# A change to a kernel

A Trainium2 kernel in raw Bass. Each change is traced through the code before it is run; then its result is given, and at the end why.

## The inputs

From the reference program:

~~~python
D_MODEL = 1024
BATCH = 1
SEQ = 128
DEPTH = 2
DEC_BATCH = 1
DEC_SEQ = 256
PAST_LEN = 128
GRID_W = 64
HEAD_DIM = 64
ATTN_SCALE = HEAD_DIM ** -0.5
H_A = 4
W_A = H_A * HEAD_DIM
RET_CHUNK = 64
GN_EPS = 1e-5
H_B = 6
KV_B = 2
W_B = H_B * HEAD_DIM
KV_W_B = KV_B * HEAD_DIM
WINDOW = 128
BAND_BLOCK = 128
ROPE_BASE = 10000.0
H_C = 6
W_C = H_C * HEAD_DIM
NA_ROWS = 8
NA_COLS = 16
NA_QBLK = 16
NA_KCOLS = 32
MIX_WIDTH = W_A + W_B + W_C
SPLIT_POINTS = (W_A, 2 * W_A, 3 * W_A, 4 * W_A, 4 * W_A + W_B, 4 * W_A + W_B + KV_W_B,
                4 * W_A + W_B + 2 * KV_W_B, 4 * W_A + W_B + 2 * KV_W_B + W_C,
                4 * W_A + W_B + 2 * KV_W_B + 2 * W_C)
IN_WIDTH = 4 * W_A + W_B + 2 * KV_W_B + 3 * W_C
N_EXPERTS = 64
TOP_K = 6
N_GROUPS = 8
TOPK_GROUPS = 4
D_EXPERT = 256
D_SHARED = 256
ROUTE_SCALE = 2.5
MOE_BLOCK = 128
ALPHA = (2 * DEPTH) ** 0.25
BETA = (8 * DEPTH) ** -0.25
LN_EPS = 1e-5
NEG_INF = -1e30
~~~

The reference program's inputs, by name, type and shape:

~~~text
x_prompt: float32 [1, 128, 1024]
x_sample: float32 [1, 256, 1024]
state_ret_fwd: float32 [1, 2, 4, 64, 64]
state_ret_bwd: float32 [1, 2, 4, 64, 64]
cache_win_k: float32 [1, 2, 2, 128, 64]
cache_win_v: float32 [1, 2, 2, 128, 64]
cache_na_k: float32 [1, 2, 6, 128, 64]
cache_na_v: float32 [1, 2, 6, 128, 64]
c: float32 [1, 1024]
c_ctx: float32 [1024]
w_in: float32 [2, 1024, 2816]
w_out: float32 [2, 1024, 1024]
ret_decay_fwd: float32 [2, 4]
ret_decay_bwd: float32 [2, 4]
ret_gn_g: float32 [2, 256]
ret_gn_b: float32 [2, 256]
win_sink: float32 [2, 6]
na_rpb: float32 [2, 6, 15, 31]
w_mod: float32 [2, 1024, 6144]
b_mod: float32 [2, 6144]
ln1_g: float32 [2, 1024]
ln1_b: float32 [2, 1024]
ln2_g: float32 [2, 1024]
ln2_b: float32 [2, 1024]
w_router: float32 [2, 1024, 64]
b_router: float32 [2, 64]
w_expert_gu: float32 [2, 64, 1024, 512]
w_expert_down: float32 [2, 64, 256, 1024]
w_shared_gu: float32 [2, 1024, 512]
w_shared_down: float32 [2, 256, 1024]
~~~

## The kernel

This version passes the check below. Parts that the changes do not touch are left out, as marked.

~~~python
import numpy as np
import concourse.bass as bass
from concourse import mybir
from contextlib import ExitStack
F32 = mybir.dt.float32
I32 = mybir.dt.int32
ALU = mybir.AluOpType
ACT = mybir.ActivationFunctionType
AX = mybir.AxisListType
P = 128
DM = 1024
KD = DM // P
DEPTH = 2
TILES = 3
TOK = TILES * P
HD = 64
CH = 512
W_IN = 2816
QA, KA, VA, GA, QB, KB, VB, QC, KC, VC = 0, 256, 512, 768, 1024, 1408, 1536, 1664, 2048, 2432
H_A, H_B, H_C = 4, 6, 6
SCALE = HD ** -0.5
ALPHA = float((2 * DEPTH) ** 0.25)
EPS = 1e-5
NEG = -1e30
BIG = 3.0e38
MARK = -3.0e38
E = 64
TOPK = 6
F = 256
ROUTE_SCALE = 2.5
FAR = 4096
NG = 4
ND = 2
UN = 4
MODC = 6 * DM // CH
INC = (W_IN + CH - 1) // CH
OUTC = DM // CH
CHUNKS = MODC + INC + OUTC + 1
NROW = 17
LN_ROW, SMALL_ROW = 12, 16
SINK, DEC = 64, 70
CONSTS = {}
def constants():
# ... lines 44 to 46 left out
    def put(name, a):
        a = np.broadcast_to(a, (P, a.shape[1])).astype(np.float32)
        CONSTS[name] = (sum(x.shape[1] for x in parts), a.shape[1])
        parts.append(a)
# ... lines 51 to 79 left out
    put("empty", np.tile([1.0 * FAR, 1.0 * FAR, 0.0], E)[None, :])
    return np.ascontiguousarray(np.concatenate(parts, 1))
NCONST = constants().shape[1] - 3 * E
def psum_groups():
    names = [("mod", n) for n in range(MODC)] + [("small",), ("gn",)]
    names += [("m", 0, c, f, w) for c in range(2) for f in range(2) for w in range(2)]
    names += [("xT", 0, t, g) for t in range(TILES) for g in range(2)]
    names += [("h", n, t) for n in range(INC) for t in range(TILES)]
    names += [("qkT", b) for b in range(15)] + [("kctxT", 0), ("kctxT", 1)]
    for h in range(H_A):
        names += [("sA", h, 0), ("sA", h, 1)]
    names += [("oA", h) for h in range(H_A)] + [("state",)]
    for g in range(12 + 1):
        if g < 12:
            names += [("s", g, i) for i in range(3)]
        if g:
            names += [("pT", g - 1, i) for i in range(3)] + [("pv", g - 1)]
    names += [("yT", b) for b in range(8)]
    names += [("b", 0, r, f) for r in range(4) for f in range(2)]
    names += [("y", n, t) for n in range(OUTC) for t in range(TILES)]
    names += [("m", 1, c, f, w) for c in range(2) for f in range(2) for w in range(2)]
    names += [("b", 1, r, f) for r in range(4) for f in range(2)]
    names += [("xT", 1, t, g) for t in range(TILES) for g in range(2)]
    names += [("logit",), ("pos",)]
    names += [("sgu", t) for t in range(TILES)]
    for t in range(TILES):
        names += [("shT", t), ("sy", t, 0), ("sy", t, 1)]
    uses = [0] * 8
    out = {}
    for n, name in enumerate(names):
        out[name] = (n % 8, uses[n % 8])
        uses[n % 8] += 1
    return out, names, uses
def build(nc, a, o):
    groups, order, bank_uses = psum_groups()
    soft = [(m, t, h) for t in range(TILES) for m in "BC" for h in (0, 3)]
    with ExitStack() as ctx:
        def sb(name, cols, dt=F32, rows=P):
            return ctx.enter_context(nc.sbuf_tensor(name, [rows, cols], dt))
        scratch_x = nc.dram_tensor("scratch_x", (TOK, DM), F32, kind="Internal").ap()
        scratch_y = nc.dram_tensor("scratch_y", (TOK * TOPK, DM), F32, kind="Internal").ap()
        slots = nc.dram_tensor("slots", (TOK * E, 3), F32, kind="Internal").ap()
        ring = [sb(f"ring{i}", KD * CH) for i in range(NG)]
        x = sb("x", TILES * DM)[:].rearrange("p (t d) -> p t d", t=TILES)
        cst = sb("cst", NCONST)
        xmT = sb("xmT", KD * TOK)[:].rearrange("p (k t) -> p k t", k=KD)
        rows = sb("rows", DM)
        condT = sb("condT", KD * 2)[:].rearrange("p (k c) -> p k c", c=2)
        cmisc = sb("cmisc", 512)
        A = sb("arena_a", TILES * W_IN + 15 * TOK)
        B = sb("arena_b", 12200)
        psum = [ctx.enter_context(nc.psum_tensor(f"bank{i}", [P, 512], F32)) for i in range(8)]
        def const(name):
            at, n = CONSTS[name]
            return cst[:, at:at + n]
        class Carve:
            def __init__(self, base, at=0):
                self.base, self.at = base, at
            def __call__(self, n):
                self.at += n
                assert self.at <= self.base.shape[1], self.at
                return self.base[:, self.at - n:self.at]
        c = Carve(A)
        xm = c(TILES * DM).rearrange("p (t d) -> p t d", t=TILES)
        raw, bmod, stage0, stage1 = c(DM), c(DM), c(CH), c(CH)
        stage = [stage0, stage1]
        cond = c(P)
        c = Carve(A)
        h = c(TILES * W_IN).rearrange("p (t d) -> p t d", t=TILES)
        qkT = c(15 * TOK).rearrange("p (b t) -> p b t", b=15)
        c = Carve(A, TILES * DM)
        xg = [c(DM), c(DM)]
        xgT = c(DM).rearrange("p (k t) -> p k t", k=KD)
        ys = [c(DM), c(DM)]
        hid, sgate = c(F), c(F)
        hT = [c(F).rearrange("p (k t) -> p k t", k=2) for _ in range(2)]
        table = c(TILES * E * 3).rearrange("p (t e v) -> p t e v", t=TILES, e=E)
        shT = c(2 * P).rearrange("p (k t) -> p k t", k=2)
        wr = c(KD * E).rearrange("p (k e) -> p k e", k=KD)
        sg_s, hid_s = [c(F) for _ in range(TILES)], [c(F) for _ in range(2)]
        c = Carve(B)
        nab = c(H_C * 256).rearrange("p (h k) -> p h k", h=H_C)
        prob = c(3 * TOK).rearrange("p (i k) -> p i k", i=3)
        probT = c(3 * TOK).rearrange("p (i k) -> p i k", i=3)
        kctx = c(10 * HD)
        kctxT = c(5 * P).rearrange("p (b k) -> p b k", b=5)
        vctx = c(8 * HD).rearrange("p (h d) -> p h d", h=8)
        s0 = c(4 * HD).rearrange("p (r g d) -> p r g d", r=2, g=2)
        gn = c(2 * 256)
        decay_f, decay_b = c(TOK), c(TOK)
# ... lines 170 to 172 left out
        kz = c(2 * 256).rearrange("p (r h d) -> p r h d", r=2, h=H_A)
        oA = c(TILES * 256).rearrange("p (t h d) -> p t h d", t=TILES, h=H_A)
        tmp = c(TILES * 256)
        ksw = c(TILES * P).rearrange("p (t d) -> p t d", t=TILES)
        stout = c(512)
        c = Carve(B)
        down = [c(2 * DM).rearrange("p (k n) -> p k n", k=2) for _ in range(ND)]
        gateb = c(2 * DM).rearrange("p (c d) -> p c d", c=2)
        lnb = c(2 * DM).rearrange("p (r d) -> p r d", r=2)
        score = c(TILES * E).rearrange("p (t e) -> p t e", t=TILES)
        sel = c(TILES * 66).rearrange("p (t e) -> p t e", t=TILES)
        sel2 = c(TILES * 66).rearrange("p (t e) -> p t e", t=TILES)
        grp = c(TILES * 12).rearrange("p (t e) -> p t e", t=TILES)
        grp2 = c(TILES * 12).rearrange("p (t e) -> p t e", t=TILES)
        top = c(24 * 8).rearrange("p (g e) -> p g e", g=24)
        top8 = c(TILES * 8).rearrange("p (t e) -> p t e", t=TILES)
        mask = c(TILES * E).rearrange("p (t e) -> p t e", t=TILES)
        posm = c(TILES * E).rearrange("p (t e) -> p t e", t=TILES)
        rank = c(TILES * E).rearrange("p (t e) -> p t e", t=TILES)
        wsum = c(8)
        counts = c(E)
        entry = c(TILES * TOPK * 3).rearrange("p (j v) -> p j v", v=3)
        of_rank = c(TILES * TOPK * E).rearrange("p (t k e) -> p t k e", t=TILES, k=TOPK)
        picked = c(TILES * TOPK * E).rearrange("p (t k e) -> p t k e", t=TILES, k=TOPK)
        place = c(TILES * TOPK)
        place_i = sb("place_i", TILES * TOPK, I32)
        most = sb("most", 2, I32)
        slot_idx = sb("slot_idx", 2 * (E + 2), I32)[:].rearrange("p (v e) -> p v e", v=2)
        slot_w = sb("slot_w", E)
        now_idx = [sb(f"now_idx{i}", 1, I32) for i in range(4)]
        c = Carve(cmisc)
        lg, dneg, small, zeta = c(8), c(8), c(80), c(8)
        mx, neg, den, sinkx, sinke, recip = c(36), c(36), c(36), c(36), c(36), c(36)
# ... lines 206 to 208 left out
        with ExitStack() as c0:
            cst_loaded, tokens_loaded, cond_loaded, cond_turned, cond_done, far_set = (
                c0.enter_context(nc.semaphore(n)) for n in
                ("cst_loaded", "tokens_loaded", "cond_loaded", "cond_turned", "cond_done", "far_set"))
            blk0 = c0.enter_context(nc.Block())
            @blk0.sync
            def _(sp):
                sp.dma_start(cst[:], a["consts"][:, 0:NCONST]).then_inc(cst_loaded, 16)
                sp.dma_start(x[:, 0, :], a["x_prompt"][0]).then_inc(tokens_loaded, 16)
                sp.dma_start(x[:, 1:3, :], a["x_sample"][0].rearrange("(t p) d -> p t d", p=P)).then_inc(tokens_loaded, 16)
                sp.dma_start(cond[0:KD, :], a["c_ctx"].rearrange("(k p) -> k p", p=P)).then_inc(cond_loaded, 16)
                sp.dma_start(cond[KD:2 * KD, :], a["c"][0].rearrange("(k p) -> k p", p=P)).then_inc(cond_loaded, 16)
                sp.wait_ge(cst_loaded, 16)
                sp.wait_ge(tokens_loaded, 32)
            @blk0.tensor
            def _(pe):
                pe.wait_ge(cst_loaded, 16)
                pe.wait_ge(cond_loaded, 32)
                pe.transpose(psum[0][:, 0:2 * KD], cond[0:2 * KD, :], const("ident")[0:2 * KD, 0:2 * KD]).then_inc(cond_turned, 1)
            @blk0.scalar
            def _(act):
                act.wait_ge(cond_turned, 1)
                act.activation(condT.rearrange("p k c -> p c k"), psum[0][:, 0:2 * KD].rearrange("p (c k) -> p c k", c=2),
                               ACT.Silu).then_inc(cond_done, 1)
                act.wait_ge(cond_done, 1)
            @blk0.gpsimd
            def _(pool):
                pool.memset(slot_idx[:, :, E:E + 2], FAR).then_inc(far_set, 1)
                pool.wait_ge(far_set, 1)
        with ExitStack() as lctx:
            l = lctx.enter_context(nc.Fori(0, DEPTH))
            def at_layer(name):
                return a[name][bass.ds(l, 1)]
            def of_layer(d, name):
                return d[name][0][bass.ds(l, 1)].rearrange("a h p d -> (a h) p d")
            layer_sems = []
            def sem(name):
                layer_sems.append(lctx.enter_context(nc.semaphore(name)))
                return layer_sems[-1]
# ... lines 248 to 269 left out
            most_ready, xg_zeroed = sem("most_ready"), sem("xg_zeroed")
            table_empty, entries_ready, entries_sent, table_loaded = (
                sem("table_empty"), sem("entries_ready"), sem("entries_sent"), sem("table_loaded"))
            ssilu_done, shid_ready, shT_ready = sem("ssilu_done"), sem("shid_ready"), sem("shT_ready")
            caches_stored, states_stored, experts_done = sem("caches_stored"), sem("states_stored"), sem("experts_done")
            back = [sem("rows_back0"), sem("rows_back1")]
            idx_seen = sem("idx_seen")
            def pass_sems(tag):
                return {n: sem(f"{n}_{tag}") for n in
                        ("slots_ready", "gathered0", "gathered1", "xT_full", "xT_ready",
                         "gu_full", "silu_done", "hid_ready", "hT_full", "hT_ready", "y_full", "ys_ready",
                         "scattered0", "scattered1", "ring_in0", "ring_in1", "ring_in2", "ring_in3", "down_in0",
                         "down_in1", "idx_set", "pass_done")}
            MAIN, OVER = pass_sems("main"), pass_sems("over")
            for i in range(NG):
                MAIN[f"ring_in{i}"] = ring_ready[i]
            for i in range(ND):
                MAIN[f"down_in{i}"] = down_ready[i]
            bctx = ExitStack()
            blk = bctx.enter_context(nc.Block())
            def done(eng, name):
                b, n = groups[name]
                eng.wait_ge(full[b], n + 1)
                return psum[b]
            def give(ins, name):
                ins.then_inc(free[groups[name][0]], 1)
            HG = [(n, t) for n in range(INC) for t in range(TILES)]
# ... lines 297 to 301 left out
            down_base = [1, 0]
            def ring_view(i):
                return ring[i][:].rearrange("p (k n) -> p k n", k=KD)
            @blk.sync
            def _(sp):
                last_use = ([("mod", i) for i in range(MODC)] + [("h", i, 2) for i in range(INC)] +
                            [("y", i, 2) for i in range(OUTC)] + [("sgu", 2)])
                def load_chunk(n, src, w=CH):
                    s = n % NG
                    if n >= NG:
                        done(sp, last_use[n - NG])
                    sp.dma_start(ring_view(s)[:, :, 0:w], src).then_inc(ring_ready[s], 16)
                def chunks(name):
                    return at_layer(name).rearrange("a (k p) n -> p (a k) n", p=P)
                for i in range(MODC):
                    load_chunk(i, chunks("w_mod")[:, :, CH * i:CH * i + CH])
                    if i == 1:
# ... lines 319 to 321 left out
                        for r, name in enumerate(("ln1_g", "ln1_b", "ln2_g", "ln2_b")):
                            sp.dma_start(rows[LN_ROW + r:LN_ROW + r + 1, :], at_layer(name)).then_inc(rows_loaded, 16)
                        at = 0
                        for name, w in (("ret_gn_g", 256), ("ret_gn_b", 256), ("b_router", E), ("win_sink", H_B),
                                        ("ret_decay_fwd", H_A), ("ret_decay_bwd", H_A)):
                            sp.dma_start(rows[SMALL_ROW:SMALL_ROW + 1, at:at + w], at_layer(name)).then_inc(rows_loaded, 16)
                            at += w
                    if i == 5:
                        at, n = CONSTS["empty"]
                        for t in range(TILES):
                            sp.dma_start(slots.rearrange("(t p e) v -> t p (e v)", p=P, e=E)[t], a["consts"][:, at:at + n]).then_inc(table_empty, 16)
                        kv = kctx.rearrange("p (h d) -> p h d", d=HD)
                        wk, nk = of_layer(a, "cache_win_k"), of_layer(a, "cache_na_k")
# ... lines 335 to 344 left out
                def load_bias(t):
                    rp = at_layer("na_rpb")
                    for rr in range(2):
                        r = 2 * t + 1 - rr
                        for hh in range(H_C):
                            src = bass.AP(rp.tensor, rp.offset + (hh * 15 * 31 + (7 - r) * 31 + 15 - 63), [[1, 64], [31, 4], [1, 64]])
                            sp.dma_start(nab[64 * rr:64 * rr + 64, hh, :].rearrange("p (r c) -> p r c", r=4), src).then_inc(bias_loaded, 16)
# ... lines 352 to 372 left out
                sp.dma_start(down[0], at_layer("w_shared_down").rearrange("a (k p) n -> p (a k) n", p=P)).then_inc(down_ready[0], 16)
                sp.dma_start(wr, at_layer("w_router").rearrange("a (k p) e -> p (a k) e", p=P)).then_inc(wr_loaded, 16)
                def expert_loads(S, q):
                    gu_v, dn_v = at_layer("w_expert_gu"), at_layer("w_expert_down")
                    b = q * E
                    def gu(i, e):
                        sp.dma_start(ring_view(i), gu_v[:, bass.ds(e, 1)].rearrange("a b (k p) n -> p (a b k) n", p=P)
                                     ).then_inc(S[f"ring_in{i}"], 16)
                    def dn(i, e):
                        sp.dma_start(down[i], dn_v[:, bass.ds(e, 1)].rearrange("a b (k p) n -> p (a b k) n", p=P)
                                     ).then_inc(S[f"down_in{i}"], 16)
                    for e in (1, 2, 3, 0):
                        if S is MAIN:
                            done(sp, last_use[max(n for n in range(CHUNKS) if n % NG == e)])
                        gu(e, e)
                        if e < ND:
                            if S is MAIN and e == 0:
                                done(sp, ("sy", 2, 1))
                            dn(e, e)
                    def turn_of_loads(it):
                        for i in range(UN):
                            sp.wait_ge(S["gu_full"], it * UN + (b + i - NG + 1))
                            gu(i, it * UN + i)
                            if isinstance(it, int) and i == 0:
                                continue
                            sp.wait_ge(S["y_full"], it * UN + (b + i - 4))
                            dn((i + 1) % ND, it * UN + (i - 3))
                    turn_of_loads(1)
                    with sp.Fori(2, E // UN) as it:
                        turn_of_loads(it)
                    for e in (E - 3, E - 2, E - 1):
                        sp.wait_ge(S["y_full"], b + e - 1)
                        dn(e % ND, e)
                sp.wait_ge(xm_ready, 2)
                sp.dma_start(scratch_x.rearrange("(t p) d -> p t d", p=P), xm).then_inc(xm_saved, 16)
                expert_loads(MAIN, 0)
                sp.wait_ge(most_ready, 1)
                with sp.If(sp.value_load(most[0:1, 0:1], min_val=0, max_val=TOK) > P):
                    sp.wait_ge(MAIN["pass_done"], 1)
                    expert_loads(OVER, 0)
                    sp.wait_ge(OVER["pass_done"], 1)
                    expert_loads(OVER, 1)
                    sp.nop()
                sp.wait_ge(experts_done, 1)
                for t in range(TILES):
# ... lines 418 to 420 left out
                    s = 2 * (t % 2)
                    sp.dma_start(ring[s][:].rearrange("p (k d) -> p k d", d=DM), src[:, 0:4, :]).then_inc(back[t % 2], 16)
                    sp.dma_start(ring[s + 1][:].rearrange("p (k d) -> p k d", d=DM)[:, 0:2, :], src[:, 4:6, :]).then_inc(back[t % 2], 16)
                for s in range(2):
                    sp.wait_ge(back[s], 64 - 32 * s)
            @blk.tensor
            def _(pe):
                turn = iter(order)
                ident, flip, ones, before = const("ident"), const("flip"), const("ones"), const("before")
                def begin(name):
                    assert next(turn) == name, name
                    b, n = groups[name]
                    if n > 0:
                        pe.wait_ge(free[b], n)
                    return psum[b]
                def end(ins, name):
                    ins.then_inc(full[groups[name][0]], 1)
                def chunk(n):
                    pe.wait_ge(ring_ready[n % NG], 16 * (n // NG + 1))
                    return ring_view(n % NG)
                def spread(name, row, c0, n, k=16):
                    bank = begin(name)
                    end(pe.matmul(bank[:, 0:n], ident[0:k, row:row + 1].to_broadcast([k, P]), rows[0:k, c0:c0 + n],
                                  start=True, stop=True), name)
                def spread_mod(which):
                    sc, sh = (mod_row["sc1"], mod_row["sh1"]) if which == 0 else (mod_row["sc2"], mod_row["sh2"])
                    for c_ in range(2):
                        for f in range(2):
                            spread(("m", which, c_, f, 0), sc + c_, CH * f, CH)
                            spread(("m", which, c_, f, 1), sh + c_, CH * f, CH)
                def spread_norm(which):
                    g = mod_row["g1"] if which == 0 else mod_row["g2"]
                    for r, row in enumerate((g, g + 1, LN_ROW + 2 * which, LN_ROW + 2 * which + 1)):
                        for f in range(2):
                            spread(("b", which, r, f), row, CH * f, CH)
                def turn_x(which):
                    for t in range(TILES):
                        for g in range(2):
                            name = ("xT", which, t, g)
                            bank = begin(name)
                            for k in range(4):
                                ins = pe.transpose(bank[:, P * k:P * k + P], xm[:, t, P * (4 * g + k):P * (4 * g + k + 1)], ident)
                            end(ins, name)
# ... lines 464 to 648 left out
                def expert_pass(S, q):
                    b, bx = q * E, q * (E + 1)
                    def turn_rows(m, half, i):
                        pe.wait_ge(S[f"gathered{i % 2}"], (half + (q * 33 + 1)) * 16)
                        pe.wait_ge(S["xT_ready"], m + (bx + 1))
                        for k in range(KD):
                            ins = pe.transpose(psum[2 + k // 4][:, P * (k % 4):P * (k % 4) + P], xg[i % 2][:, P * k:P * k + P], ident)
                        ins.then_inc(S["xT_full"], 1)
                    def down_rows(it, i):
                        e, s = it * UN + i, i % 2
                        pe.wait_ge(S["hT_ready"], e + (b + 2))
                        pe.wait_ge(S["ys_ready"], e + (b + 1))
                        pe.wait_ge(S[f"down_in{s}"], (it * 2 + (i // 2 + (down_base[s] if S is MAIN else 0) + q * (E // ND) + 1)) * 16)
                        for f in range(2):
                            for k in range(2):
                                ins = pe.matmul(psum[5 + f][:, :], hT[s][:, k, :], down[s][:, k, CH * f:CH * f + CH],
                                                start=(k == 0), stop=(k == 1))
                        ins.then_inc(S["y_full"], 1)
                    def turn_of_experts(it):
                        for i in range(UN):
                            e = it * UN + i
                            pe.wait_ge(S["xT_ready"], e + (bx + 2))
                            pe.wait_ge(S["hid_ready"], e + (b + 1))
                            pe.wait_ge(S[f"ring_in{i}"], (it + ((ring_base[i] if S is MAIN else 0) + q * (E // NG) + 1)) * 16)
                            for k in range(KD):
                                ins = pe.matmul(psum[i % 2][:, :], xgT[:, k, :], ring_view(i)[:, k, :], start=(k == 0), stop=(k == KD - 1))
                            ins.then_inc(S["gu_full"], 1)
                            turn_rows(e + 1, it * 2 + (i + 1) // 2, i + 1)
                            pe.wait_ge(S["hid_ready"], e + (b + 3))
                            pe.wait_ge(S["hT_ready"], e + (b + 1))
                            for k in range(2):
                                ins = pe.transpose(psum[4][:, P * k:P * k + P], hid[:, P * k:P * k + P], ident)
                            ins.then_inc(S["hT_full"], 1)
                            if not (isinstance(it, int) and i == 0):
                                down_rows(it, i - 1)
                    turn_rows(0, 0, 0)
                    turn_of_experts(0)
                    with pe.Fori(1, E // UN) as it:
                        turn_of_experts(it)
                    down_rows(E // UN, -1)
                expert_pass(MAIN, 0)
                pe.wait_ge(most_ready, 1)
                with pe.If(pe.value_load(most[0:1, 0:1], min_val=0, max_val=TOK) > P):
                    expert_pass(OVER, 0)
                    expert_pass(OVER, 1)
                    pe.nop()
            @blk.vector
            def _(dve):
                steps = [0]
                def link(ins):
                    steps[0] += 1
                    ins.then_inc(dve_step, 1)
                    dve.wait_ge(dve_step, steps[0])
# ... lines 702 to 709 left out
                for s in range(2):
                    dve.wait_ge(stage_sent[s], 16 * MODC // 2)
                dve.tensor_tensor(rows[0:12, :], raw[0:12, :], bmod[0:12, :], ALU.add).then_inc(rows_ready, 1)
                bank = done(dve, ("small",))
                link(dve.tensor_copy(small[:, 0:E + 14], bank[:, 0:E + 14]))
# ... lines 715 to 719 left out
                link(dve.tensor_scalar(zeta, dec, 0.0, None, ALU.min))
                dve.tensor_tensor(lg, zeta, lg, ALU.subtract).then_inc(lg_ready, 1)
                def modulate(which):
                    for c_ in range(2):
# ... lines 724 to 869 left out
                    def from_psum(z, g, t=t):
                        for n in range(OUTC):
                            bank = done(dve, ("y", n, t))
                            cols = slice(CH * n, CH * n + CH)
                            link(dve.tensor_tensor(z[:, cols], bank[:, :], g[:, cols], ALU.mult))
                            dve.sem_inc(free[groups[("y", n, t)][0]], 1)
# ... lines 876 to 926 left out
                link(dve.tensor_reduce(place, picked.rearrange("p t k e -> p (t k) e"), AX.X, ALU.add))
                dve.tensor_copy(place_i[:], place).then_inc(entries_ready, 1)
                link(dve.tensor_reduce(wsum[:, 4:5], bank[:, TILES * E:TILES * E + E], AX.X, ALU.max))
                dve.sem_inc(free[groups[("pos",)][0]], 1)
                dve.tensor_copy(most[:, 0:1], wsum[:, 4:5]).then_inc(most_ready, 1)
                def shared_tail(t):
                    bank = done(dve, ("shT", t))
                    link(dve.tensor_copy(shT, bank[:, 0:2 * P].rearrange("p (k t) -> p k t", k=2)))
                    dve.sem_inc(free[groups[("shT", t)][0]], 1)
                    dve.sem_inc(shT_ready, 1)
                    dve.wait_ge(xm_saved, 16)
                    for f in range(2):
                        bank = done(dve, ("sy", t, f))
                        give(dve.tensor_copy(xm[:, t, CH * f:CH * f + CH], bank[:, :]), ("sy", t, f))
                for t in range(TILES):
                    bank = done(dve, ("sgu", t))
                    dve.wait_ge(ssilu_done, t + 1)
                    if t >= 2:
                        done(dve, ("shT", t - 2))
                    link(dve.tensor_tensor(hid_s[t % 2], sg_s[t], bank[:, F:2 * F], ALU.mult))
                    dve.sem_inc(free[groups[("sgu", t)][0]], 1)
                    dve.sem_inc(shid_ready, 1)
                    if t:
                        shared_tail(t - 1)
                shared_tail(TILES - 1)
                def expert_pass(S, q, p):
                    b = q * E
                    if p:
                        dve.wait_ge(MAIN["pass_done"], 1)
                    if q:
                        dve.wait_ge(S["pass_done"], q)
                    else:
                        dve.sem_inc(S["hid_ready"], 2)
                        dve.sem_inc(S["hT_ready"], 1)
                        dve.sem_inc(S["ys_ready"], 1)
                    dve.wait_ge(table_loaded, 16)
                    dve.tensor_copy(slot_idx[:, :, 0:E], table[:, p, :, 0:2].rearrange("p e v -> p v e"))
                    dve.tensor_copy(slot_w[:], table[:, p, :, 2]).then_inc(S["slots_ready"], 1)
                    dve.wait_ge(S["slots_ready"], q + 1)
                    def rows_out(it, i):
                        s = i % 2
                        dve.wait_ge(S["y_full"], it * UN + (b + i + 1))
                        if not (isinstance(it, int) and it * UN + i < 2):
                            dve.wait_ge(S[f"scattered{s}"], (it * 2 + (i // 2 + q * (E // 2))) * 16)
                        dve.tensor_copy(ys[s][:, 0:CH], psum[5][:, :])
                        dve.tensor_copy(ys[s][:, CH:DM], psum[6][:, :]).then_inc(S["ys_ready"], 1)
                    def turn_of_experts(it):
                        for i in range(UN):
                            e = it * UN + i
                            dve.wait_ge(S["silu_done"], e + (b + 1))
                            dve.scalar_tensor_tensor(out=hid, in0=sgate, scalar=slot_w[:, e:e + 1] if isinstance(e, int) else slot_w[:, bass.ds(e, 1)],
                                                     in1=psum[i % 2][:, F:2 * F], op0=ALU.mult, op1=ALU.mult).then_inc(S["hid_ready"], 1)
                            dve.wait_ge(S["hT_full"], e + (b + 1))
                            dve.tensor_copy(hT[i % 2], psum[4][:, 0:2 * P].rearrange("p (k t) -> p k t", k=2)).then_inc(S["hT_ready"], 1)
                            if not (isinstance(it, int) and i == 0):
                                rows_out(it, i - 1)
                    turn_of_experts(0)
                    with dve.Fori(1, E // UN) as it:
                        turn_of_experts(it)
                    rows_out(E // UN, -1)
                expert_pass(MAIN, 0, 0)
                dve.wait_ge(most_ready, 1)
                with dve.If(dve.value_load(most[0:1, 0:1], min_val=0, max_val=TOK) > P):
                    expert_pass(OVER, 0, 1)
                    expert_pass(OVER, 1, 2)
                    dve.nop()
                for t in range(TILES):
                    def from_rows(z, g, t=t):
                        s = 2 * (t % 2)
                        dve.wait_ge(back[t % 2], 32 * (t // 2 + 1))
                        r4 = ring[s][:].rearrange("p (k d) -> p k d", d=DM)
                        r2 = ring[s + 1][:].rearrange("p (k d) -> p k d", d=DM)
                        for k in range(4):
                            link(dve.tensor_tensor(z, z, r4[:, k, :], ALU.add))
                        for k in range(2):
                            link(dve.tensor_tensor(z, z, r2[:, k, :], ALU.add))
                        link(dve.tensor_tensor(z, z, g, ALU.mult))
# ... lines 1004 to 1006 left out
            def _(act):
                for n in range(MODC):
                    act.wait_ge(stage_ready, n + 1)
                    r = 2 * (n // 2)
                    act.dma_start(raw[r:r + 2, CH * (n % 2):CH * (n % 2) + CH], stage[n % 2][0:2, :]).then_inc(stage_sent[n % 2], 16)
                act.wait_ge(dneg_ready, 1)
                act.activation(lg, dneg, ACT.Exp).then_inc(act_step, 1)
# ... lines 1014 to 1019 left out
                def turned(which):
                    for t in range(TILES):
                        for g in range(2):
                            name = ("xT", which, t, g)
                            bank = done(act, name)
                            give(act.activation(xmT[:, 4 * g:4 * g + 4, P * t:P * t + P],
                                                bank[:, :].rearrange("p (k t) -> p k t", k=4), ACT.Copy), name)
                            act.wait_ge(free[groups[name][0]], groups[name][1] + 1)
                            act.sem_inc(xmT_ready, 1)
# ... lines 1029 to 1095 left out
                def norm_rows(which):
                    if which:
                        act.wait_ge(x_ready, TILES)
                    else:
                        act.wait_ge(states_stored, 32)
                    for r in range(4):
                        for f in range(2):
                            bank = done(act, ("b", which, r, f))
                            dst = (gateb[:, r, :] if r < 2 else lnb[:, r - 2, :])[:, CH * f:CH * f + CH]
                            give(act.activation(dst, bank[:, :], ACT.Copy), ("b", which, r, f))
                            act.wait_ge(free[groups[("b", which, r, f)][0]], groups[("b", which, r, f)][1] + 1)
                            act.sem_inc(b_ready, 1)
# ... lines 1108 to 1114 left out
                act.activation(score, bank[:, 0:TILES * E].rearrange("p (t e) -> p t e", t=TILES), ACT.Sigmoid).then_inc(score_ready, 1)
                act.wait_ge(score_ready, 1)
                act.sem_inc(free[groups[("logit",)][0]], 1)
                for t in range(TILES):
                    bank = done(act, ("sgu", t))
                    act.activation(sg_s[t], bank[:, 0:F], ACT.Silu).then_inc(ssilu_done, 1)
                def expert_pass(S, q):
                    b, bx = q * E, q * (E + 1)
                    if S is OVER and not q:
                        act.wait_ge(MAIN["xT_ready"], E + 2)
                    if not q:
                        act.sem_inc(S["xT_ready"], 1)
                    def turned_rows(m):
                        act.wait_ge(S["xT_full"], m + (bx + 1))
                        act.activation(xgT[:, 0:4, :], psum[2][:, :].rearrange("p (k t) -> p k t", k=4), ACT.Copy)
                        act.activation(xgT[:, 4:8, :], psum[3][:, :].rearrange("p (k t) -> p k t", k=4), ACT.Copy).then_inc(S["xT_ready"], 1)
                    turned_rows(0)
                    with act.Fori(0, E // UN) as it:
                        for i in range(UN):
                            e = it * UN + i
                            act.wait_ge(S["gu_full"], e + (b + 1))
                            act.wait_ge(S["hid_ready"], e + (b + 2))
                            act.activation(sgate, psum[i % 2][:, 0:F], ACT.Silu).then_inc(S["silu_done"], 1)
                            turned_rows(e + 1)
                expert_pass(MAIN, 0)
                act.wait_ge(most_ready, 1)
                with act.If(act.value_load(most[0:1, 0:1], min_val=0, max_val=TOK) > P):
                    expert_pass(OVER, 0)
                    expert_pass(OVER, 1)
                    act.nop()
                for t in range(TILES):
                    act.wait_ge(lvar_ready, TILES + t + 1)
                    act.activation(rstd, rstd, ACT.Sqrt).then_inc(lroot_ready, 1)
            @blk.gpsimd
            def _(pool):
                def mask_bias(t):
                    pool.wait_ge(bias_loaded, 32 * H_C * (t + 1))
                    nm = const("na_mask").unsqueeze(1).to_broadcast([P, H_C, 256])
                    pool.tensor_tensor(nab, nab, nm, ALU.add).then_inc(bias_masked, 1)
# ... lines 1154 to 1161 left out
                pool.wait_ge(table_empty, 16 * TILES)
                pool.wait_ge(entries_ready, 1)
                for j in range(TILES * TOPK):
                    pool.indirect_dma_start(slots, bass.IndirectOffsetOnAxis(ap=place_i[:, j:j + 1], axis=0),
                                            entry[:, j, :], None, bounds_check=TOK * E - 1, oob_is_err=False
                                            ).then_inc(entries_sent, 16)
                pool.wait_ge(entries_sent, 16 * TILES * TOPK)
                pool.dma_start(table.rearrange("p t e v -> p t (e v)"), slots.rearrange("(t p e) v -> p t (e v)", p=P, e=E)).then_inc(table_loaded, 16)
                pool.wait_ge(yT_ready, 8)
# ... lines 1171 to 1175 left out
                def expert_pass(S, q):
                    b, bx, bi = q * E, q * (E + 1), q * (2 * E + 2)
                    pool.wait_ge(S["slots_ready"], q + 1)
                    def gather(par, e, n):
                        pool.tensor_copy(now_idx[par][:], slot_idx[:, 0, e:e + 1] if isinstance(e, int) else slot_idx[:, 0, bass.ds(e, 1)]
                                         ).then_inc(S["idx_set"], 1)
                        pool.wait_ge(S["idx_set"], n)
                        pool.sem_inc(idx_seen, 1)
                        pool.indirect_dma_start(xg[par], None, scratch_x,
                                                bass.IndirectOffsetOnAxis(ap=now_idx[par][:], axis=0),
                                                bounds_check=TOK - 1, oob_is_err=False).then_inc(S[f"gathered{par}"], 16)
                    if q:
                        pool.wait_ge(S["xT_full"], bx)
                    gather(0, 0, bi + 1)
                    gather(1, 1, bi + 2)
                    def scatter(par, e, n):
                        pool.wait_ge(S["ys_ready"], e + (b + 2))
                        pool.tensor_copy(now_idx[2 + par][:], slot_idx[:, 1, e:e + 1] if isinstance(e, int) else slot_idx[:, 1, bass.ds(e, 1)]
                                         ).then_inc(S["idx_set"], 1)
                        pool.wait_ge(S["idx_set"], n)
                        pool.sem_inc(idx_seen, 1)
                        pool.indirect_dma_start(scratch_y, bass.IndirectOffsetOnAxis(ap=now_idx[2 + par][:], axis=0),
                                                ys[par], None, bounds_check=TOK * TOPK - 1, oob_is_err=False
                                                ).then_inc(S[f"scattered{par}"], 16)
                    def turn_of_experts(it):
                        for i in range(UN):
                            e = it * UN + i
                            first = isinstance(it, int) and i == 0
                            pool.wait_ge(S["xT_full"], e + (bx + 1))
                            gather(i % 2, e + 2, e * 2 + (bi + (3 if first else 2)))
                            if not first:
                                scatter((i - 1) % 2, it * UN + (i - 1), e * 2 + (bi + 3))
                    turn_of_experts(0)
                    with pool.Fori(1, E // UN) as it:
                        turn_of_experts(it)
                    scatter(1, E - 1, bi + 2 * E + 2)
                    for par in range(2):
                        pool.wait_ge(S[f"scattered{par}"], 16 * (E // 2) * (q + 1))
                        pool.wait_ge(S[f"gathered{par}"], 16 * 33 * (q + 1))
                    pool.wait_ge(S["xT_full"], bx + E + 1)
                    pool.sem_inc(S["pass_done"], 1)
                expert_pass(MAIN, 0)
# ... lines 1218 to 1229 left out
        with ExitStack() as c1:
            tokens_stored = c1.enter_context(nc.semaphore("tokens_stored"))
            blk1 = c1.enter_context(nc.Block())
            @blk1.sync
            def _(sp):
                sp.dma_start(o["y_prompt"][0], x[:, 0, :]).then_inc(tokens_stored, 16)
                sp.dma_start(o["y_sample"][0].rearrange("(t p) d -> p t d", p=P), x[:, 1:3, :]).then_inc(tokens_stored, 16)
                sp.wait_ge(tokens_stored, 32)
INPUTS = ("x_prompt", "x_sample", "state_ret_fwd", "state_ret_bwd", "cache_win_k", "cache_win_v", "cache_na_k",
# ... lines 1239 to 1241 left out
OUTPUTS = (("y_prompt", (1, P, DM)), ("y_sample", (1, 2 * P, DM)),
# ... lines 1243 to 1245 left out
def kernel(**inputs):
# ... lines 1247 to 1252 left out
    for name in INPUTS + ("consts",):
        v = constants() if name == "consts" else _np.ascontiguousarray(inputs[name])
        arrays[f"in_{name}"] = v
        a[name] = nc.dram_tensor(f"in_{name}", v.shape, _mybir.dt.from_np(v.dtype), kind="ExternalInput").ap()
    for name, shape in OUTPUTS:
        o[name] = nc.dram_tensor(f"out_{name}", shape, _mybir.dt.float32, kind="ExternalOutput").ap()
# ... lines 1259 to 1262 left out
~~~

## The check

Each version is built for the chip and then run in the instruction-level simulator with its race detector on. The run must end, and the outputs must be finite and agree with the reference within bounds. A version can fail by a data race, a semaphore race, a deadlock, NaN or inf, wrong values, a read of memory that it has not written, or a refusal by the build. The simulator fills memory that was never written with NaN and refuses most reads of bytes that still belong to an earlier tile.

## Change 1, to the kernel above

~~~diff
--- before.py
+++ after.py
@@ -3,6 +3,7 @@
 from concourse import mybir
 from contextlib import ExitStack
 F32 = mybir.dt.float32
+F32R = mybir.dt.float32r
 I32 = mybir.dt.int32
 ALU = mybir.AluOpType
 ACT = mybir.ActivationFunctionType
@@ -114,8 +115,13 @@
     groups, order, bank_uses = psum_groups()
     soft = [(m, t, h) for t in range(TILES) for m in "BC" for h in (0, 3)]
     with ExitStack() as ctx:
+        begins = {}
         def sb(name, cols, dt=F32, rows=P):
-            return ctx.enter_context(nc.sbuf_tensor(name, [rows, cols], dt))
+            t = ctx.enter_context(nc.sbuf_tensor(name, [rows, cols], dt))
+            begins[name] = nc.sbuf_base - 4 * cols
+            return t
+        def rounded(name, base, cols, at=0):
+            return nc.alloc_sbuf_tensor_at(name, [P, cols], F32R, offset=begins[base] + 4 * at)[:]
         scratch_x = nc.dram_tensor("scratch_x", (TOK, DM), F32, kind="Internal").ap()
         scratch_y = nc.dram_tensor("scratch_y", (TOK * TOPK, DM), F32, kind="Internal").ap()
         slots = nc.dram_tensor("slots", (TOK * E, 3), F32, kind="Internal").ap()
@@ -149,14 +155,18 @@
         qkT = c(15 * TOK).rearrange("p (b t) -> p b t", b=15)
         c = Carve(A, TILES * DM)
         xg = [c(DM), c(DM)]
-        xgT = c(DM).rearrange("p (k t) -> p k t", k=KD)
+        xgT_at = c.at
+        c(DM)
         ys = [c(DM), c(DM)]
         hid, sgate = c(F), c(F)
         hT = [c(F).rearrange("p (k t) -> p k t", k=2) for _ in range(2)]
         table = c(TILES * E * 3).rearrange("p (t e v) -> p t e v", t=TILES, e=E)
-        shT = c(2 * P).rearrange("p (k t) -> p k t", k=2)
-        wr = c(KD * E).rearrange("p (k e) -> p k e", k=KD)
         sg_s, hid_s = [c(F) for _ in range(TILES)], [c(F) for _ in range(2)]
+        xgT_lo_at, high1_at = c.at, c.at + DM
+        c(DM)
+        high1 = c(KD * CH // 2)
+        shT = high1[:, 0:2 * P].rearrange("p (k t) -> p k t", k=2)
+        wr = high1[:, 2 * P:2 * P + KD * E].rearrange("p (k e) -> p k e", k=KD)
         c = Carve(B)
         nab = c(H_C * 256).rearrange("p (h k) -> p h k", h=H_C)
         prob = c(3 * TOK).rearrange("p (i k) -> p i k", i=3)
@@ -192,8 +202,15 @@
         wsum = c(8)
         counts = c(E)
         entry = c(TILES * TOPK * 3).rearrange("p (j v) -> p j v", v=3)
-        of_rank = c(TILES * TOPK * E).rearrange("p (t k e) -> p t k e", t=TILES, k=TOPK)
-        picked = c(TILES * TOPK * E).rearrange("p (t k e) -> p t k e", t=TILES, k=TOPK)
+        high0_at = c.at
+        high0 = c(2 * TILES * TOPK * E)
+        of_rank = high0[:, 0:TILES * TOPK * E].rearrange("p (t k e) -> p t k e", t=TILES, k=TOPK)
+        picked = high0[:, TILES * TOPK * E:].rearrange("p (t k e) -> p t k e", t=TILES, k=TOPK)
+        xT_hi = rounded("xT_hi", "arena_a", DM, xgT_at).rearrange("p (k t) -> p k t", k=KD)
+        xT_lo = rounded("xT_lo", "arena_a", DM, xgT_lo_at).rearrange("p (k t) -> p k t", k=KD)
+        w_hi = [rounded(f"w_hi{j}", n, KD * CH // 2, at).rearrange("p (k n) -> p k n", k=KD // 2)
+                for j, (n, at) in enumerate((("arena_b", high0_at), ("arena_a", high1_at)))]
+        w_lo = [rounded(f"w_lo{i}", f"ring{i}", KD * CH).rearrange("p (k n) -> p k n", k=KD) for i in range(NG)]
         place = c(TILES * TOPK)
         place_i = sb("place_i", TILES * TOPK, I32)
         most = sb("most", 2, I32)
@@ -277,7 +294,7 @@
             def pass_sems(tag):
                 return {n: sem(f"{n}_{tag}") for n in
                         ("slots_ready", "gathered0", "gathered1", "xT_full", "xT_ready",
-                         "gu_full", "silu_done", "hid_ready", "hT_full", "hT_ready", "y_full", "ys_ready",
+                         "wh_ready", "wl_ready", "half_used", "xh_ready", "silu_done", "hid_ready", "hT_full", "hT_ready", "y_full", "ys_ready",
                          "scattered0", "scattered1", "ring_in0", "ring_in1", "ring_in2", "ring_in3", "down_in0",
                          "down_in1", "idx_set", "pass_done")}
             MAIN, OVER = pass_sems("main"), pass_sems("over")
@@ -391,7 +408,7 @@
                             dn(e, e)
                     def turn_of_loads(it):
                         for i in range(UN):
-                            sp.wait_ge(S["gu_full"], it * UN + (b + i - NG + 1))
+                            sp.wait_ge(S["half_used"], it * (2 * UN) + 2 * (b + i - NG + 1))
                             gu(i, it * UN + i)
                             if isinstance(it, int) and i == 0:
                                 continue
@@ -669,17 +686,21 @@
                             e = it * UN + i
                             pe.wait_ge(S["xT_ready"], e + (bx + 2))
                             pe.wait_ge(S["hid_ready"], e + (b + 1))
-                            pe.wait_ge(S[f"ring_in{i}"], (it + ((ring_base[i] if S is MAIN else 0) + q * (E // NG) + 1)) * 16)
-                            for k in range(KD):
-                                ins = pe.matmul(psum[i % 2][:, :], xgT[:, k, :], ring_view(i)[:, k, :], start=(k == 0), stop=(k == KD - 1))
-                            ins.then_inc(S["gu_full"], 1)
+                            for j in range(2):
+                                pe.wait_ge(S["wl_ready"], e * 2 + (2 * b + j + 1))
+                                for k in range(4 * j, 4 * j + 4):
+                                    wh, wl = w_hi[j][:, k - 4 * j, :], w_lo[i][:, k, :]
+                                    pe.matmul(psum[i % 2][:, :], xT_hi[:, k, :], wh, start=(k == 0), stop=False)
+                                    pe.matmul(psum[i % 2][:, :], xT_lo[:, k, :], wh, start=False, stop=False)
+                                    ins = pe.matmul(psum[i % 2][:, :], xT_hi[:, k, :], wl, start=False, stop=(k == KD - 1))
+                                ins.then_inc(S["half_used"], 1)
                             turn_rows(e + 1, it * 2 + (i + 1) // 2, i + 1)
                             pe.wait_ge(S["hid_ready"], e + (b + 3))
                             pe.wait_ge(S["hT_ready"], e + (b + 1))
                             for k in range(2):
                                 ins = pe.transpose(psum[4][:, P * k:P * k + P], hid[:, P * k:P * k + P], ident)
                             ins.then_inc(S["hT_full"], 1)
-                            if not (isinstance(it, int) and i == 0):
+                            if not (isinstance(it, int) and e == 0):
                                 down_rows(it, i - 1)
                     turn_rows(0, 0, 0)
                     turn_of_experts(0)
@@ -950,7 +971,7 @@
                         shared_tail(t - 1)
                 shared_tail(TILES - 1)
                 def expert_pass(S, q, p):
-                    b = q * E
+                    b, bx = q * E, q * (E + 1)
                     if p:
                         dve.wait_ge(MAIN["pass_done"], 1)
                     if q:
@@ -959,6 +980,7 @@
                         dve.sem_inc(S["hid_ready"], 2)
                         dve.sem_inc(S["hT_ready"], 1)
                         dve.sem_inc(S["ys_ready"], 1)
+                        dve.sem_inc(S["xT_ready"], 1)
                     dve.wait_ge(table_loaded, 16)
                     dve.tensor_copy(slot_idx[:, :, 0:E], table[:, p, :, 0:2].rearrange("p e v -> p v e"))
                     dve.tensor_copy(slot_w[:], table[:, p, :, 2]).then_inc(S["slots_ready"], 1)
@@ -970,19 +992,40 @@
                             dve.wait_ge(S[f"scattered{s}"], (it * 2 + (i // 2 + q * (E // 2))) * 16)
                         dve.tensor_copy(ys[s][:, 0:CH], psum[5][:, :])
                         dve.tensor_copy(ys[s][:, CH:DM], psum[6][:, :]).then_inc(S["ys_ready"], 1)
+                    def low_weights(it, i, j):
+                        dve.wait_ge(S["wh_ready"], it * (2 * UN) + (2 * (b + i) + j + 1))
+                        half = slice(4 * j, 4 * j + 4)
+                        dve.tensor_tensor(w_lo[i % UN][:, half, :], ring_view(i % UN)[:, half, :], w_hi[j].bitcast(F32), ALU.subtract).then_inc(S["wl_ready"], 1)
+                    def low_rows(e):
+                        dve.wait_ge(S["xh_ready"], e + (bx + 1))
+                        for g in range(2):
+                            ks = slice(4 * g, 4 * g + 4)
+                            ins = dve.tensor_tensor(xT_lo[:, ks, :], psum[2 + g][:, :].rearrange("p (k t) -> p k t", k=4),
+                                                    xT_hi[:, ks, :].bitcast(F32), ALU.subtract)
+                        ins.then_inc(S["xT_ready"], 1)
                     def turn_of_experts(it):
                         for i in range(UN):
                             e = it * UN + i
+                            last = isinstance(it, int) and e == E - 1
+                            if not last:
+                                low_weights(it, i + 1, 0)
                             dve.wait_ge(S["silu_done"], e + (b + 1))
                             dve.scalar_tensor_tensor(out=hid, in0=sgate, scalar=slot_w[:, e:e + 1] if isinstance(e, int) else slot_w[:, bass.ds(e, 1)],
                                                      in1=psum[i % 2][:, F:2 * F], op0=ALU.mult, op1=ALU.mult).then_inc(S["hid_ready"], 1)
                             dve.wait_ge(S["hT_full"], e + (b + 1))
                             dve.tensor_copy(hT[i % 2], psum[4][:, 0:2 * P].rearrange("p (k t) -> p k t", k=2)).then_inc(S["hT_ready"], 1)
-                            if not (isinstance(it, int) and i == 0):
+                            low_rows(e + 1)
+                            if not last:
+                                low_weights(it, i + 1, 1)
+                            if not (isinstance(it, int) and e == 0):
                                 rows_out(it, i - 1)
+                    low_weights(0, 0, 0)
+                    low_weights(0, 0, 1)
+                    low_rows(0)
                     turn_of_experts(0)
-                    with dve.Fori(1, E // UN) as it:
+                    with dve.Fori(1, E // UN - 1) as it:
                         turn_of_experts(it)
+                    turn_of_experts(E // UN - 1)
                     rows_out(E // UN, -1)
                 expert_pass(MAIN, 0, 0)
                 dve.wait_ge(most_ready, 1)
@@ -1121,21 +1164,41 @@
                 def expert_pass(S, q):
                     b, bx = q * E, q * (E + 1)
                     if S is OVER and not q:
-                        act.wait_ge(MAIN["xT_ready"], E + 2)
-                    if not q:
-                        act.sem_inc(S["xT_ready"], 1)
-                    def turned_rows(m):
+                        act.wait_ge(MAIN["pass_done"], 1)
+                    def high_rows(m):
                         act.wait_ge(S["xT_full"], m + (bx + 1))
-                        act.activation(xgT[:, 0:4, :], psum[2][:, :].rearrange("p (k t) -> p k t", k=4), ACT.Copy)
-                        act.activation(xgT[:, 4:8, :], psum[3][:, :].rearrange("p (k t) -> p k t", k=4), ACT.Copy).then_inc(S["xT_ready"], 1)
-                    turned_rows(0)
-                    with act.Fori(0, E // UN) as it:
+                        act.activation(xT_hi[:, 0:4, :], psum[2][:, :].rearrange("p (k t) -> p k t", k=4), ACT.Copy)
+                        act.activation(xT_hi[:, 4:8, :], psum[3][:, :].rearrange("p (k t) -> p k t", k=4), ACT.Copy
+                                       ).then_inc(S["xh_ready"], 1)
+                    def high_weights(it, i, j):
+                        s = i % UN
+                        if j == 0:
+                            act.wait_ge(S[f"ring_in{s}"], (it + (i // UN + (ring_base[s] if S is MAIN else 0) + q * (E // NG) + 1)) * 16)
+                        if not (isinstance(it, int) and b + it * UN + i == 0):
+                            act.wait_ge(S["half_used"], it * (2 * UN) + (2 * (b + i) + j - 1))
+                        act.activation(w_hi[j], ring_view(s)[:, 4 * j:4 * j + 4, :], ACT.Copy).then_inc(S["wh_ready"], 1)
+                    def turn_of_experts(it):
                         for i in range(UN):
                             e = it * UN + i
-                            act.wait_ge(S["gu_full"], e + (b + 1))
+                            last = isinstance(it, int) and e == E - 1
+                            if not last:
+                                high_weights(it, i + 1, 0)
+                            act.wait_ge(S["half_used"], e * 2 + (2 * b + 2))
                             act.wait_ge(S["hid_ready"], e + (b + 2))
                             act.activation(sgate, psum[i % 2][:, 0:F], ACT.Silu).then_inc(S["silu_done"], 1)
-                            turned_rows(e + 1)
+                            high_rows(e + 1)
+                            if not last:
+                                high_weights(it, i + 1, 1)
+                    if S is MAIN:
+                        act.wait_ge(entries_ready, 1)
+                    high_weights(0, 0, 0)
+                    if S is MAIN:
+                        done(act, ("sy", 2, 1))
+                    high_weights(0, 0, 1)
+                    high_rows(0)
+                    with act.Fori(0, E // UN - 1) as it:
+                        turn_of_experts(it)
+                    turn_of_experts(E // UN - 1)
                 expert_pass(MAIN, 0)
                 act.wait_ge(most_ready, 1)
                 with act.If(act.value_load(most[0:1, 0:1], min_val=0, max_val=TOK) > P):
~~~

### Trace

1. The diff in order.
   - F32R is added. `sb` records `begins[name]`, and `rounded` places F32R tensors over existing bytes.
   - Arena A: xgT becomes a bare offset, shT and wr move into `high1`, sg_s and hid_s move down, and a low-row area is added.
   - Arena B: of_rank and picked become slices of `high0`. New views are xT_hi, xT_lo, w_hi[2] and w_lo[4].
   - Semaphores: gu_full is removed; wh_ready, wl_ready, half_used and xh_ready are added.
   - sp waits on half_used. PE runs three F32R products per k into bank i%2.
   - DVE gains low_weights, low_rows and the xT_ready seed. ACT gains high_weights and high_rows, and its loops are peeled.

2. Does arena A fit? It has 3·2816 + 15·384 = 14208 columns. From 3072: xg 5120, xgT 6144, ys 8192, hid/sgate 8704, hT 9216, table 9792, sg_s 10560, hid_s 11072, low rows 12096, high1 14144. It fits with 64 columns free. shT plus wr need 768 of the 2048 columns in high1.

3. Does arena B fit? down 4096, gateb 6144, lnb 8192, score 8384, sel and sel2 8780, grp and grp2 8852, top 9044, top8 9068, mask, posm and rank 9644, wsum 9652, counts 9716, entry 9770, high0 12074, place 12092 of 12200. w_hi[0] covers 9770..11818 and touches neither entry nor place.

4. Do the aliases land where intended? ring is 16384 bytes, arena_a 56832, arena_b 48800; all are multiples of 32, so end minus 4·cols is the start if the base rises by the size. xT_hi takes the old xgT bytes, and w_lo[i] is exactly ring i. No total grows.

5. Are the operands legal? ACT writes F32R from PSUM or SBUF. DVE subtracts one PSUM and one SBUF input, or two SBUF inputs on all 128 partitions, so the Trainium skill's rule of one PSUM tensor input holds. `w_lo` written over in0 is the same pattern at the same addresses. The matmul has F32R on both sides and 512 columns, one bank. `start` is true only at k=0 on the first product, so no later product clears the bank's bits.

6. Who frees the bytes that w_hi overlays? w_hi[0] overlays of_rank and picked. ACT first does `act.wait_ge(entries_ready, 1)`; that increment is on the place_i copy, after the linked reduce of picked. w_hi[1] overlays shT and wr. ACT does `done(act, ("sy", 2, 1))`, the last shared matmul, behind the logit and every shT read in PE order. The writes themselves were consumed by PE. Both are closed.

7. wr is now DMAed to columns 12352..12864, over qkT blocks 10 and 11. The wait before this load is left out. The load to down[0] just ahead covers nab and part of prob, whose last reads come behind the score matmuls, so its necessary wait also covers qkT's score reads. This rests partly on unseen lines.

8. Weight handshake, expert n (with q·64 folded in). ACT j=0 waits ring_in, then half_used ≥ 2n+j−1. For n=1, j=0 that is 1: expert 0's first half. For n=1, j=1 it is 2. The reader of w_hi[j] for n−1 increments to 2(n−1)+j+1, the same number. For n=60 from it=14, i=4: 112+8−1 = 119, correct. ring_in for i=4 adds i//UN=1.

9. DVE low_weights waits wh_ready ≥ 2n+j+1. ACT increments in the order (0,0),(0,1),(1,0),(1,1), so this matches; it=14, i=4, j=0 gives 121. PE waits wl_ready ≥ 2e+j+1. Can sp overwrite a ring slot early? For n=4 it waits half_used ≥ 2: expert 0's matmuls are done, which follow DVE's write, which follows ACT's read. At n=63 it is 120, experts 0 to 59. Closed.

10. Rows. DVE seeds xT_ready to 1; low_rows(m) takes it to m+2. PE turn_rows(m) needs m+1: low_rows(m−1) has finished banks 2 and 3, and it began only after xh_ready, so ACT had finished too. Neither bank has ACT and DVE reading together, since low_rows waits for ACT's second copy. xT_hi is overwritten only after xT_full ≥ m+1, behind expert m−1's products in PE order. The second pass has bx=65: after the first, xT_ready is 66 and turn_rows(0) asks 66.

11. Is there a cycle within expert e? PE half 0 needs low_weights(e,0) from the previous trip and half 1 needs low_weights(e,1). ACT high_weights(e+1,0) needs half_used 2e+1, and DVE low_weights(e+1,0) follows. ACT Silu needs 2e+2; DVE hid follows. PE turn_rows(e+1) needs xT_ready e+2, already given, then hid_ready e+3 = 2+(e+1). hT_full, the hT copy, high_rows(e+1), low_rows(e+1), both second halves and rows_out(e−1) with y_full e all advance. At e=0 this runs from the seeds. No engine waits for one behind it.

12. Ends and peels. ACT Fori(0,15) plus it=15, DVE 0, Fori(1,15), 15: each covers 64 experts. `last` at e=63 skips expert 64's weights but keeps rows 64, which PE transposes and pool expects as xT_full 65. rows_out(15,−1) waits scattered1 ≥ 29·16; experts 1 to 57 odd are 29. The changed `e == 0` test keeps rows_out at e=60.

13. Could OVER meet MAIN's tail? ACT and DVE wait MAIN pass_done, which pool gives after the last scatter, behind DVE's rows_out(63), itself behind low_rows(64). OVER xT_ready is seeded only after that, so PE cannot enter banks 2 and 3 early. For q=1, ACT waits the new ring_in and half_used ≥ 127.

14. First use on MAIN: high_weights(0,0,0) waits ring_in0; sp issues gu(0,0) after sgu and before its own wait on ("sy", 2, 1), so ACT's wait is not circular. ring_base is defined in left-out lines, and PE used it with the same expression. New semaphores come through `sem`, like the others of the layer; six more in total.

15. Values: hi·hi + lo·hi + hi·lo omits only lo·lo, a product of two residuals, so the split stays close to fp32. The residual is taken from the value as rounded by ACT, which is what PE reads.

16. No fault remains. The riskiest new access is DVE's in-place w_lo write over a ring slot that sp reloads, closed by the half_used wait. Residual risk is the address arithmetic, the wr move behind unseen waits, and small precision drift. The forecast is a pass.

Verdict before the run: it passes the check (chance of passing: 85 in 100).

### Result

The version was refused by the build.

~~~text
AssertionError: SBUF tensor w_hi0_51 offset=217672 not aligned to 32
  line 1322, in kernel: build(nc, a, o)
  line 211, in build: w_hi = [rounded(f"w_hi{j}", n, KD * CH // 2, at).rearrange("p (k n) -> p k n", k=KD // 2)
  line 124, in rounded: return nc.alloc_sbuf_tensor_at(name, [P, cols], F32R, offset=begins[base] + 4 * at)[:]
~~~

## Trying a fix

The message refuses `w_hi0_51` because its byte offset 217672 is 8 past a multiple of 32. The change sets `high0_at = c.at` directly after `entry`. The arena B carves up to that point total 9770 columns, or 39080 bytes, also 8 past such a multiple, so `begins["arena_b"]` is 178592, which is aligned. Carved float32 slices never had to meet this rule, but `alloc_sbuf_tensor_at` in `rounded` does. The repair can start `high0` at a multiple of eight columns. Six columns before it give 9776 and keep `w_hi[0]` at the start of `high0`, whereas moving only the view would shift it against its carve. The other arena starts, 5120, 11072 and 12096 columns, are already multiples of eight, and the ring views start at column zero.

~~~diff
--- before.py
+++ after.py
@@ -203,4 +203,5 @@
         counts = c(E)
         entry = c(TILES * TOPK * 3).rearrange("p (j v) -> p j v", v=3)
+        c(-c.at % 8)
         high0_at = c.at
         high0 = c(2 * TILES * TOPK * E)
~~~

The view moves 24 bytes to 217696, exactly 6803 times 32. `high0` then covers columns 9776 to 12080 and `place` ends at 12098 of 12200, so nothing grows and the waits protect the same tensors. The refusal came before the layer semaphores and engine code were built. Six more semaphores, the F32R operands, the moved `wr` and the two-part precision could still show a second fault. The traced handshakes hold, so a pass is likelier. Chance of passing: 77 in 100.

The patched version passed the check.

The run confirms that the shifted start is accepted and that no second fault shows in the simulator; the patched version was not run on a chip. The patch cures the fault for the check. It keeps every part of the change and adds no wait, at the cost of six unused columns of arena B. No other printed placement needs mending.

## Why change 1 failed

The rule comes from the builder: a tensor placed at a fixed SBUF offset as in `rounded` must start at a multiple of 32 bytes. The Trainium skill's page "SBUF — State Buffer" asks only that an operand start at a multiple of its element size, 4 bytes here, so the builder's check is the stricter one.

Before the change, `of_rank` and `picked` were slices of the arena, with no placed tensor of their own, so their start was never tested.

On a chip. The build refuses this version, so no program exists and nothing reaches a chip.

The trace in hindsight. Step 4 left out the deciding test, and step 3 had supplied the number for it. Step 4 says "ring is 16384 bytes, arena_a 56832, arena_b 48800; all are multiples of 32". It tested the sizes of the bases and then asked only whether the views land on the intended bytes. It never applied the same 32 to the term `4 * at` in `offset=begins[base] + 4 * at`.

Step 3 had printed "w_hi[0] covers 9770..11818". Dividing each of the four carved starts by 8 columns would have singled out that one.

Step 5 asked whether operands are legal for their engines, but did not ask what the new placement call accepts. Step 16 is false where it says "No fault remains" and forecasts a pass; it named "the address arithmetic" as residual risk without doing it. The column sums of steps 2 and 3 recount correctly, as do the sampled semaphore values in steps 8 and 12.

To carry over. When a change places a tensor at a computed byte offset inside an existing SBUF arena, reduce every such offset modulo 32, including the carve position and not just the base. Tables carved ahead of it whose column counts are not multiples of eight, such as the 198 columns of `sel` and the 54 of `entry` here, are what shift it.
